# A change to a kernel

A Trainium2 kernel in Tile. Each change is traced through the code before it is run; then its result is given, and at the end why.

## The inputs

From the reference program:

~~~python
D_MODEL = 1024
BATCH = 1
SEQ = 512
DEPTH = 1
D_MIX = D_MODEL
D_CONF = D_MIX // 4
D_ATT = D_MIX // 4
D_SC = D_MIX // 4
D_POOL = D_MIX - D_CONF - D_ATT - D_SC
HEAD_DIM = 64
N_ATT_HEADS = D_ATT // HEAD_DIM
CONF_KERNEL = 31
SC_KERNEL = 3
POOL_WINDOWS = (2, 4, 8, 16)
N_POOL_GROUPS = len(POOL_WINDOWS)
POOL_GROUP_DIM = D_POOL // N_POOL_GROUPS
D_FF = 4 * D_MODEL
D_PLE = 256
Q_BLOCK = 128
EPS = 1e-6
SPLITS = (2 * D_CONF, D_ATT, D_ATT, D_ATT, N_ATT_HEADS, D_SC, D_SC, D_SC, D_POOL)
D_IN = sum(SPLITS)
SPLIT_IDX = tuple(int(s) for s in np.cumsum(SPLITS)[:-1])
HQ_A = 8
HKV_A = 2
DH_A = 64
WINDOW = 128
BLOCK_A = 128
H_B = 4
DK_B = 128
DV_B = 256
GK_RANK = 16
GATE_NORMALIZER = 16.0
CHUNK_B = 64
SUB_B = 16
D_FF_2 = 2816
CONV_W = 3
QA_W = HQ_A * DH_A
KVA_W = HKV_A * DH_A
QKB_W = H_B * DK_B
VB_W = H_B * DV_B
SPLITS_2 = (QA_W, KVA_W, KVA_W, QKB_W, QKB_W, VB_W, VB_W, GK_RANK, D_MODEL, D_MODEL)
_drawn_inputs = setup_inputs
def setup_inputs(seed=0):
    out = dict(first_inputs(seed))
    for name, value in second_inputs(seed + 1).items():
        if name != "x":
            out[name + "_2"] = value
    return out
def setup_inputs(seed=0):
    import zlib
    import numpy as np
    out = dict(_drawn_inputs(seed))
    spreads = {}
    factors = {'b_forget': 8.0,
     'conf_ln_g': 3.285,
     'conf_ln_b': 8.0,
     'pool_scale': 2.877,
     'g_ple_pre': 5.432,
     'ln_mix_g_2': 3.074,
     'q_norm_g_2': 8.0,
     'k_norm_g_2': 8.0,
     'sinks_2': 200.0,
     'b_gk_2': 7.726,
     'gla_norm_g_2': 7.176,
     'ln_ffn_g_2': 2.71,
     'conv_b_2': 8.0}
    for name, (base, spread) in spreads.items():
        noise = np.random.default_rng([zlib.crc32(name.encode()), seed]).standard_normal(out[name].shape)
        drawn = base * np.exp(spread * noise) if base else spread * noise
        out[name] = jnp.asarray(drawn.astype(out[name].dtype))
    for name, factor in factors.items():
        out[name] = (out[name] * factor).astype(out[name].dtype)
    return out
~~~

## The kernel

This version passes the check below. Parts that the changes do not touch are left out, as marked.

~~~python
import itertools
from contextlib import ExitStack
import numpy as np
import concourse.bacc as bacc
import concourse.bass as bass
import concourse.tile as tile
from concourse import mybir
from concourse.bass_utils import run_bass_kernel_spmd
F32 = mybir.dt.float32
F32R = mybir.dt.float32r
BF16 = mybir.dt.bfloat16
U8 = mybir.dt.uint8
I32 = mybir.dt.int32
AF = mybir.ActivationFunctionType
ALU = mybir.AluOpType
AX = mybir.AxisListType
P = 128
S = 512
D = 1024
KT = D // P
NB = S // P
EPS = 1e-6
NEG = -1.0e30
CONF_KERNEL = 31
POOL_WINDOWS = (2, 4, 8, 16)
D_FF = 4096
HT = D_FF // P
D_FF_2 = 2816
HT2 = D_FF_2 // P
HCUT = (0, 11, 22, 32)
LEVELS = (64, 32, 16, 8, 4, 2, 1)
Z1 = dict(conf_a=0, conf_b=256, q=512, k=768, v=1024, f=1280, sc_h=1284, sc_b=1540, sc_c=1796, pool=2052)
Z2 = dict(qa=0, ka=512, va=640, qb=768, kb=1280, vb=1792, rb=2816, gk=3840, ga=3856, gb=4880)
_PRM = [
# ... lines 35 to 40 left out
PRM = {}
# ... lines 42 to 45 left out
NPRM = _o
def _range(c, n=P):
    return tuple(range(c, c + n))
def weight_plan():
    plan = []
    def chunk(name, blocks, pool=False):
        plan.append((name, blocks, pool))
    def kouter(name, tiles, ks, per=2, pool=0):
        for n, i in enumerate(range(0, len(ks), per)):
            chunk(name, [(k, c) for k in ks[i : i + per] for c in tiles], pool and n % pool == pool - 1)
    def mtile(name, c, ks, per=8, pool=False):
        for i in range(0, len(ks), per):
            chunk(name, [(k, c) for k in ks[i : i + per]], pool)
# ... lines 59 to 75 left out
    def ple(i):
        chunk("p", [(k, _range(0, S)) for k in range(2)])
        chunk("w_ple_proj", [(k, _range(m * P)) for m in range(4 * i, 4 * i + 4) for k in range(2)])
# ... lines 79 to 93 left out
    def head(h):
        if h:
            chunk("w_in_2", [(k, _range(z["vb"] + 256 * h, 256)) for k in range(4)])
            chunk("w_in_2", [(k, _range(z["vb"] + 256 * h, 256)) for k in range(4, 8)])
        mtile("w_in_2", _range(z["qb"] + h * P), k8)
        mtile("w_in_2", _range(z["kb"] + h * P), k8)
    def gate(h):
        for m in (2 * h, 2 * h + 1):
            mtile("w_in_2", _range(z["rb"] + m * P), k8)
# ... lines 103 to 130 left out
PLAN = weight_plan()
CHUNK_COLS = [sum(len(c) for _, c in blocks) for _, blocks, _ in PLAN]
NWT = sum(CHUNK_COLS) * P
WMAX = max(CHUNK_COLS)
RAW_BUFS = 3
SPL_BUFS = 3
LOAD_AHEAD = 4
SPLIT_AHEAD = 2
class SumSq:
    def __init__(self, bd):
        self.bd, self.parts = bd, []
        self.a = None
    def add(self, src, scale=1.0, last=False, eng=None):
        bd = self.bd
        if self.a is None:
            self.a = bd.sp.tile([P, S], F32, tag="acc", name=bd.name("acc"), bufs=2)
            self.parts.append(self.a)
            bd.nc.scalar.activation(self.a, src, AF.Square, scale=scale)
            return
        q = bd.sp.tile([P, S], F32, tag="sq", name=bd.name("sq"), bufs=2)
        bd.nc.scalar.activation(q, src, AF.Square, scale=scale)
        if last:
            self.parts.append(q)
        else:
            (eng or bd.nc.vector).tensor_tensor(self.a, self.a, q, ALU.add)
class Builder:
    def __init__(self, tc, A, ctx):
        self.tc, self.nc, self.A, self.ctx = tc, tc.nc, A, ctx
        self.n = 0
        self.const = ctx.enter_context(tc.tile_pool(name="const", bufs=1))
        self.wp = ctx.enter_context(tc.tile_pool(name="wp", bufs=1))
        self.sp = ctx.enter_context(tc.tile_pool(name="sp", bufs=1))
        self.raws, self.spl = [], []
        self.wpos = 0
        self.clock, self.tasks = 0.0, []
    def name(self, s):
        self.n += 1
        return f"{s}_{self.n}"
    def load_consts(self):
        nc, A, c = self.nc, self.A, self.const
        def ld(n, shape, dt=F32):
            t = c.tile(shape, dt, name=n)
            nc.scalar.dma_start(t, A[n])
            return t
        warm = c.tile([P, 1], F32, name="warm0")
# ... lines 176 to 180 left out
        self.ones = c.tile([P, P], F32, name="ones")
        nc.vector.memset(self.ones, 1.0)
        self.eps = c.tile([P, 1], F32, name="eps")
        nc.vector.memset(self.eps, EPS)
    def load_more_consts(self):
        nc, A, c = self.nc, self.A, self.const
        def ld(n, shape, dt=F32):
            t = c.tile(shape, dt, name=n)
            nc.sync.dma_start(t, A[n])
            return t
        tmp = self.wp.tile([P, WMAX], F32, tag="raw", name="masks", bufs=RAW_BUFS)
        nc.sync.dma_start(tmp[:, :960], A["masks"])
        self.identb = c.tile([P, P], BF16, name="identb")
        nc.vector.tensor_copy(self.identb, self.ident)
        self.cmask = c.tile([P, P], BF16, name="cmask")
        nc.vector.tensor_copy(self.cmask, tmp[:, 0:128])
        self.smask = c.tile([P, 256], BF16, name="smask")
        nc.vector.tensor_copy(self.smask, tmp[:, 128:384])
        self.lmask = c.tile([P, 7 * 256 + 512], U8, name="lmask")
        for i, (o, w) in enumerate([(384 + 64 * i, 64) for i in range(7)] + [(832, 128)]):
            nc.vector.tensor_copy(
                self.lmask[:, i * 256 : i * 256 + NB * w].rearrange("p (c k) -> p c k", c=NB),
# ... lines 203 to 205 left out
        self.hconf = c.tile([P, 2 * CONF_KERNEL], F32, name="hconf")
        nc.vector.tensor_scalar(self.hconf, self.p("conf_dw"), 0.5, None, ALU.mult)
        self.hlg = c.tile([P, 2], F32, name="hlg")
        nc.vector.tensor_scalar(self.hlg, self.p("conf_ln_g"), 0.5, None, ALU.mult)
        self.hlb = c.tile([P, 2], F32, name="hlb")
        nc.vector.tensor_scalar(self.hlb, self.p("conf_ln_b"), 0.5, None, ALU.mult)
        self.hple = c.tile([P, 8], F32, name="hple")
        nc.vector.tensor_scalar(self.hple, self.p("g_ple_post"), 0.5, None, ALU.mult)
        self.gqk = c.tile([P, 1], F32, name="gqk")
        nc.vector.tensor_tensor(self.gqk, self.p("gq"), self.p("gk"), ALU.mult)
    def p(self, n, i=None, w=1):
        o, tot = PRM[n]
        if i is None:
            return self.prm[:, o : o + tot]
        return self.prm[:, o + i : o + i + w]
    def _dma(self, i):
        cols = CHUNK_COLS[i]
        off = sum(CHUNK_COLS[:i]) * P
        raw = self.wp.tile([P, WMAX], F32, tag="raw", name=f"raw{i}", bufs=RAW_BUFS)
        self.nc.sync.dma_start(
            raw[:, :cols], self.A["wst"][off : off + cols * P].rearrange("(p c) -> p c", p=P)
        )
        self.raws.append(raw)
    def _split(self, i):
        nc = self.nc
        cols = CHUNK_COLS[i]
        hi = self.wp.tile([P, WMAX], F32R, tag="whi", name=f"whi{i}", bufs=SPL_BUFS)
        lo = self.wp.tile([P, WMAX], F32R, tag="wlo", name=f"wlo{i}", bufs=SPL_BUFS)
        raw = self.raws[i]
        with self.tc.high_priority():
            nc.scalar.activation(hi[:, :cols], raw[:, :cols], AF.Copy)
            eng = nc.gpsimd if PLAN[i][2] else nc.vector
            eng.tensor_tensor(lo[:, :cols], raw[:, :cols], hi[:, :cols].bitcast(F32), ALU.subtract)
        self.spl.append((hi, lo))
    def prefetch(self):
        while len(self.raws) < min(len(PLAN), self.wpos + LOAD_AHEAD):
            self._dma(len(self.raws))
        while len(self.spl) < min(len(PLAN), self.wpos + SPLIT_AHEAD):
            self._split(len(self.spl))
    def nextw(self, ahead=True):
        i = self.wpos
        self.wpos += 1
        if ahead:
            self.prefetch()
        while len(self.raws) <= i:
            self._dma(len(self.raws))
        while len(self.spl) <= i:
            self._split(len(self.spl))
        hi, lo = self.spl[i]
        out, c = [], 0
        for _, cols in PLAN[i][1]:
            out.append((hi[:, c : c + len(cols)], lo[:, c : c + len(cols)]))
            c += len(cols)
        return out
    def spawn(self, delay, gen):
        task = [self.clock + delay, gen]
        self.tasks.append(task)
        return task
    def tick(self, us):
        self.clock += us
        for task in list(self.tasks):
            if task[0] <= self.clock:
                self._step(task)
    def _step(self, task):
        d = next(task[1], None)
        if d is None:
            self.tasks.remove(task)
        else:
            task[0] = self.clock + d
    def finish(self, task):
        while task in self.tasks:
            self._step(task)
    def mm3(self, ps, w, x, first, last, **kw):
        mm = self.nc.tensor.matmul
        (wh, wl), (xh, xl) = w, x
        mm(ps, wl, xh, start=first, stop=False, **kw)
        mm(ps, wh, xh, start=False, stop=False, **kw)
        mm(ps, wh, xl, start=False, stop=last, **kw)
    def mm3_tok(self, ps, x, w, first, last):
        mm = self.nc.tensor.matmul
        (wh, wl), (xh, xl) = w, x
        mm(ps, xh, wl, start=first, stop=False)
        mm(ps, xh, wh, start=False, stop=False)
        mm(ps, xl, wh, start=False, stop=last)
    def mm(self, *a, **k):
        self.nc.tensor.matmul(*a, **k)
    def kouter(self, nm, xs, ks=range(8), per=2):
        pss = [self.mmps() for _ in range(nm)]
        ks = list(ks)
        mm = self.nc.tensor.matmul
        for i in range(0, len(ks), per):
            w = self.nextw()
            for a, k in enumerate(ks[i : i + per]):
                first, last = i + a == 0, i + a == len(ks) - 1
                xh, xl = xs[k]
                for m in range(nm):
                    wh, wl = w[a * nm + m]
                    mm(pss[m], wl, xh, start=first, stop=False)
                    mm(pss[m], wh, xh, start=False, stop=False)
                self.tick(nm * 0.43)
                for m in range(nm):
                    wh, wl = w[a * nm + m]
                    mm(pss[m], wh, xl, start=False, stop=last)
                self.tick(nm * 0.215)
        return pss
    def mtile(self, xs, ks=range(8), per=8):
        ps = self.mmps()
        ks = list(ks)
        for i in range(0, len(ks), per):
            w = self.nextw()
            for a, k in enumerate(ks[i : i + per]):
                self.mm3(ps, w[a], xs[k], i + a == 0, i + a == len(ks) - 1)
                self.tick(0.645)
        return ps
    def split(self, src, hi, lo, scale=None):
        nc = self.nc
        h32 = hi.bitcast(F32)
        if scale is None:
            nc.scalar.activation(hi, src, AF.Copy)
            nc.vector.tensor_tensor(lo, src, h32, ALU.subtract)
        else:
            nc.scalar.activation(hi, src, AF.Copy if isinstance(scale, float) else AF.Identity, scale=scale)
            nc.vector.scalar_tensor_tensor(lo, src, scale, h32, ALU.mult, ALU.subtract)
    def rsqrt(self, r, src, scale):
        V = self.nc.vector
        w = src.shape[1]
        x, t = (self.sp.tile([P, w], F32, tag=f"nr{i}{w}", name=self.name("nr"), bufs=2) for i in "xt")
        V.tensor_scalar(x, src, scale, EPS, ALU.mult, ALU.add)
        V.tensor_scalar(r.bitcast(I32), x.bitcast(I32), -0.5, float(0x5F1FFFF9), ALU.mult, ALU.add)
        for c, d in ((-0.703952253, 0.703952253 * 2.38924456), (-0.50000016, 1.50000047)):
            V.tensor_tensor(t, r, r, ALU.mult)
            V.scalar_tensor_tensor(t, t, c, x, ALU.mult, ALU.mult)
            V.scalar_tensor_tensor(r, t, d, r, ALU.add, ALU.mult)
    def rstd_tok(self, parts, scale, sel=None, n=1, tag="rc", ptag="aux", sqrt=False):
        nc = self.nc
        sel = self.ones[:, :1] if sel is None else sel
        ps = self.aux("st", ptag)
        for i, a in enumerate(parts):
            for b in range(NB):
                self.mm(
                    ps[:, b * n : (b + 1) * n], a[:, b * P : (b + 1) * P], sel, start=(i == 0 and b == 0),
                    stop=(i == len(parts) - 1), skip_group_check=True,
                )
        r = self.sp.tile([P, NB * n], F32, tag=tag, name=self.name(tag), bufs=3)
        if sqrt:
            nc.scalar.activation(r, ps[:, : NB * n], AF.Sqrt, bias=self.eps, scale=scale)
            nc.vector.reciprocal(r, r)
        else:
            self.rsqrt(r, ps[:, : NB * n], scale)
        return r
    def bcast(self, r, ptag="aux"):
        nc = self.nc
        ps = self.aux("bc", ptag)
        dg = self.sp.tile([P, S], F32, tag="dg", name=self.name("dg"), bufs=1)
        idb = self.ident.rearrange("p (o k) -> p o k", o=1).to_broadcast([P, 2, P])
        for i in range(2):
            s = slice(i * 256, i * 256 + 256)
            rb = r[:, 2 * i : 2 * i + 2].rearrange("p (b o) -> p b o", o=1).to_broadcast([P, 2, P])
            nc.vector.tensor_tensor(dg[:, s].rearrange("p (b k) -> p b k", b=2), idb, rb, ALU.mult)
            self.mm(ps[:, s], self.ones, dg[:, s], start=True, stop=True)
        return ps
    def bcast_sb(self, r, ptag="aux"):
        ps = self.bcast(r, ptag)
        R = self.sp.tile([P, S], F32, tag="rst", name=self.name("R"), bufs=2)
        self.nc.scalar.activation(R, ps, AF.Copy)
        return R
    def rchain(self, sq, scale, ptag="aux", sqrt=False):
        self.rc = self.rstd_tok(sq.parts, scale, ptag=ptag, sqrt=sqrt)
        yield 1.2 if sqrt else 2.4
        self.R = self.bcast_sb(self.rc, ptag)
    def sumsq(self):
        return SumSq(self)
    def pair(self, pool, tag, bufs):
        hi = pool.tile([P, S], F32R, tag=tag + "h", name=self.name(tag + "h"), bufs=bufs)
        lo = pool.tile([P, S], F32R, tag=tag + "l", name=self.name(tag + "l"), bufs=bufs)
        return hi, lo
    def psum_phase(self, ctx, name, **tags):
        self.banks, self.cycle = {}, itertools.cycle(["mm"])
        for tag, bufs in tags.items():
            pool = self.tc.tile_pool(name=name + tag, bufs=bufs, space=bass.MemoryType.PSUM, reuse_waits="tile")
            self.banks[tag] = ctx.enter_context(pool)
    def aux(self, what, tag="aux"):
        return self.banks[tag].tile([P, S], F32, tag=tag, name=self.name(what))
    def mmps(self):
        return self.aux("mm", next(self.cycle))
    def post_norm(self, sq, mg, gpost, gpre, spill=None, fill=None):
        nc = self.nc
        sq2 = self.sumsq()
        xs = []
        V, SC = nc.vector, nc.scalar
        E = mybir.EngineType
        with self.tc.manual_schedule(engines={E.DVE, E.Activation, E.PE}):
            fill = fill() if fill else iter(())
            ev = [next(fill, None)]
            r = self.rstd_tok(sq.parts, 1.0 / D, ptag="sw", sqrt=True)
            ev.append(next(fill, None))
            R = self.bcast(r, "sw")
            ev += fill
            for m in range(8):
                if m < len(ev) and ev[m]:
                    ev[m]()
                V.scalar_tensor_tensor(mg[m], mg[m], gpost[:, m : m + 1], R, ALU.mult, ALU.mult)
                V.tensor_tensor(self.h[m], self.h[m], mg[m], ALU.add)
                hi, lo = self.pair(self.xp, "x", 8)
                xs.append((hi, lo))
                SC.activation(hi, self.h[m], AF.Identity, scale=self.p(gpre, m))
                if m:
                    self.lo_split(m - 1, xs, gpre)
                if spill is not None:
                    nc.sync.dma_start(spill[m], self.h[m])
            self.lo_split(7, xs, gpre)
        for m in range(8):
            sq2.add(self.h[m], eng=nc.gpsimd)
        return xs, sq2
    def lo_split(self, m, xs, gpre):
        hi, lo = xs[m]
        self.nc.vector.scalar_tensor_tensor(lo, self.h[m], self.p(gpre, m), hi.bitcast(F32), ALU.mult, ALU.subtract)
    def block1_mixer(self):
        nc, A = self.nc, self.A
        V, SC = nc.vector, nc.scalar
        hip = self.tc.high_priority
        with self.tc.tile_pool(name="m1", bufs=1) as pl, ExitStack() as ctx:
            self.psum_phase(ctx, "ps1", mm=4, lg=2, pt=1, aux=1)
            def t(tag, bufs, shape=None, dt=F32):
                return pl.tile(shape or [P, S], dt, tag=tag, name=self.name(tag), bufs=bufs)
            xs = []
            sq = self.sumsq()
            for k in range(8):
                hi, lo = self.pair(self.xp, "x", 8)
                self.split(self.h[k], hi, lo, self.p("g_mix_pre", k))
                xs.append((hi, lo))
            for k in range(8):
                sq.add(self.h[k], last=(k == 7))
            rc = self.rstd_tok(sq.parts, 1.0 / D)
            R = self.bcast_sb(rc)
            mix = [None] * 8
            pb0, pa0, pb1, pa1 = self.kouter(4, xs, per=1)
            conv = []
            for i, (pb, pa) in enumerate(((pb0, pa0), (pb1, pa1))):
                th, ga = t("s", 4), t("s", 4)
                up = t("pad", 4, [P, S + 32])
                nc.gpsimd.memset(up[:, :30], 0.0)
                with hip():
                    V.tensor_tensor(th, pb, R, ALU.mult)
                    V.tensor_tensor(ga, pa, R, ALU.mult)
                SC.activation(th, th, AF.Tanh, scale=0.5)
                V.scalar_tensor_tensor(up[:, 30 : 30 + S], th, 1.0, ga, ALU.add, ALU.mult)
                conv.append(up)
            self.load_more_consts()
            wpool = t("wpool", 1, [P, 256])
            nc.sync.dma_start(wpool, A["wpool"])
            one256 = t("one256", 1, [P, P])
            V.memset(one256, 1.0 / 256.0)
# ... lines 459 to 461 left out
            for b in range(NB):
                ps = self.mmps()[:, :260]
                for k in range(8):
                    xh, xl = xs[k]
                    self.mm3_tok(ps, (xh[:, b * P : b * P + P], xl[:, b * P : b * P + P]), w[k], k == 0, k == 7)
                with hip():
                    SC.activation(vtok[:, b, :], ps[:, :256], AF.Identity, scale=rc[:, b : b + 1])
                    V.scalar_tensor_tensor(
                        lf[:, b, :], ps[:, 256:260], rc[:, b : b + 1], self.p("b_forget", 0, 4), ALU.mult, ALU.add
# ... lines 471 to 475 left out
            lfp = t("lfp", 1, [P, NB, P])
            nc.gpsimd.memset(lfp, 0.0)
            V.scalar_tensor_tensor(lfp[:, :, 0:128:32], lf, 0.0, l1, ALU.min, ALU.subtract)
            psc = self.aux("psc")
# ... lines 480 to 545 left out
            for i in range(2):
# ... lines 547 to 574 left out
                self.mm(ps, wpool[:, i * P : (i + 1) * P], d, start=True, stop=True)
                mix[6 + i] = self.pair(pl, "mix", 4)
                self.split(ps, *mix[6 + i], self.p("pool_scale", i))
            us = []
# ... lines 579 to 586 left out
            for i in range(2):
                self.mm(pm, one256, us[i], start=(i == 0), stop=(i == 1))
            sq = self.sumsq()
            for i in range(2):
                V.tensor_tensor(us[i], us[i], pm, ALU.subtract)
                sq.add(us[i], last=(i == 1))
            Rc = self.bcast(self.rstd_tok(sq.parts, 1.0 / 256, ptag="lg"), "lg")
            ys = []
            for i in range(2):
                u = us[i]
                V.tensor_tensor(u, u, Rc, ALU.mult)
                th = t("s", 4)
                SC.activation(th, u, AF.Tanh, scale=self.hlg[:, i : i + 1], bias=self.hlb[:, i : i + 1])
                V.tensor_scalar(u, u, self.p("conf_ln_g", i), self.p("conf_ln_b", i), ALU.mult, ALU.add)
                V.scalar_tensor_tensor(th, th, 1.0, u, ALU.add, ALU.mult)
# ... lines 602 to 605 left out
            for m in range(2):
                ps = self.aux("pw", "lg")
                for k in range(2):
                    self.mm3(ps, w[2 * m + k], ys[k], k == 0, k == 1)
                mix[m] = self.pair(self.xp, "x", 8)
                self.split(ps, *mix[m])
            mg = [self.mgp.tile([P, S], F32, tag="mg", name=self.name("mg"), bufs=8) for _ in range(8)]
            sq = self.sumsq()
            def evac(m, ps):
                sq.add(ps, last=(m == 7))
                SC.activation(mg[m], ps, AF.Copy)
                if m == 4:
                    w = self.sp.tile([P, 1], F32, name="warm1")
                    SC.activation(w, mg[m][:, :1], AF.Sqrt, bias=self.eps, scale=0.0)
# ... lines 620 to 625 left out
    def block1_mlp(self, sq, mg, spill):
        nc, A = self.nc, self.A
        V, SC = nc.vector, nc.scalar
        hip = self.tc.high_priority
        with self.tc.tile_pool(name="f1", bufs=1, reuse_waits="tile") as pl, ExitStack() as ctx:
            self.cycle = itertools.cycle(["mm"] * 4 + ["gl"] * 2)
            ctx.enter_context(self.tc.manual_schedule(engines={mybir.EngineType.PE}))
            def t(tag, bufs, shape=None, dt=F32):
                return pl.tile(shape or [P, S], dt, tag=tag, name=self.name(tag), bufs=bufs)
            pe = []
            def ple_proj():
                p_ = self.nextw()
                w = self.nextw(False)
                for m in range(4):
                    ps = self.mmps()
                    for k in range(2):
                        self.mm3(ps, w[2 * m + k], p_[k], k == 0, k == 1)
                    e = t("pe", 8)
                    pe.append(e)
                    yield lambda e=e, ps=ps: SC.activation(e, ps, AF.Copy)
            xs, sq = self.post_norm(sq, mg, self.p("g_mix_post"), "g_mlp_pre", fill=ple_proj)
            mg = [self.mgp.tile([P, S], F32, tag="mg", name=self.name("mg"), bufs=8) for _ in range(8)]
            def up_evac(ps):
                a = t("s", 3)
                V.scalar_tensor_tensor(a, ps, 0.0, R, ALU.max, ALU.mult)
                SC.activation(a, a, AF.Square)
                pr = self.pair(pl, "hid", HCUT[1])
                self.split(a, *pr)
                return pr
            hid = {}
            rt = self.spawn(19.0, self.rchain(sq, 1.0 / D, "sw", True))
            pss = self.kouter(4, xs)
            pss.append(self.mtile(xs))
            self.finish(rt)
            R = self.R
            sq = self.sumsq()
            for i, ps in enumerate(pss):
                hid[i] = up_evac(ps)
            for c in range(len(HCUT) - 1):
# ... lines 665 to 668 left out
                for m in range(8):
                    ps = self.mtile(hid, ks, 6)
                    if c == 0:
                        SC.activation(mg[m], ps, AF.Copy)
                    else:
                        V.tensor_tensor(mg[m], mg[m], ps, ALU.add)
                    if c == len(HCUT) - 2:
                        sq.add(mg[m], last=(m == 7))
            xs, sq = self.post_norm(sq, mg, self.p("g_mlp_post"), "g_ple_pre", fill=ple_proj)
            rt = self.spawn(19.0, self.rchain(sq, 1.0 / D, "sw", True))
            pss = self.kouter(4, xs)
            pss.append(self.mtile(xs))
            self.finish(rt)
            R = self.R
            sq = self.sumsq()
            def gate_evac(m, ps):
                a = t("s", 3)
                V.tensor_tensor(a, ps, R, ALU.mult)
                SC.activation(a, a, AF.Tanh, scale=0.5)
                V.scalar_tensor_tensor(pe[m], a, 1.0, pe[m], ALU.add, ALU.mult)
                sq.add(pe[m], 0.5, eng=nc.gpsimd)
            for m, ps in enumerate(pss):
                gate_evac(m, ps)
            gate_evac(5, self.mtile(xs))
            st, bc = self.aux("st", "sw"), self.aux("bc", "sw")
            dg = self.sp.tile([P, S], F32, tag="dg", name=self.name("dg"), bufs=1)
            r = self.sp.tile([P, NB], F32, tag="rc", name=self.name("rc"), bufs=3)
            parts = sq.parts + [self.sp.tile([P, S], F32, tag="sq", name=self.name("sq"), bufs=2) for _ in range(2)]
            idb = self.ident.rearrange("p (o k) -> p o k", o=1).to_broadcast([P, 2, P])
            def sums(i, hf):
                for b in (2 * hf, 2 * hf + 1):
                    self.mm(
                        st[:, b : b + 1], parts[i][:, b * P : (b + 1) * P], self.ones[:, :1], start=(i == 0 and b == 0),
                        stop=(i == 2), skip_group_check=True,
                    )
            def first_sums():
                sums(0, 0)
                sums(0, 1)
                yield from ()
            def chain(hf):
                s = slice(256 * hf, 256 * hf + 256)
                sums(1, hf)
                sums(2, hf)
                rb = r[:, 2 * hf : 2 * hf + 2]
                self.rsqrt(rb, st[:, 2 * hf : 2 * hf + 2], 1.0 / D)
                V.tensor_tensor(
                    dg[:, s].rearrange("p (b k) -> p b k", b=2), idb,
                    rb.rearrange("p (b o) -> p b o", o=1).to_broadcast([P, 2, P]), ALU.mult,
                )
                yield 2.2
                self.mm(bc[:, s], self.ones, dg[:, s], start=True, stop=True)
            def norm(m, s):
                V.scalar_tensor_tensor(pe[m][:, s], pe[m][:, s], self.hple[:, m : m + 1], bc[:, s], ALU.mult, ALU.mult)
                V.tensor_tensor(self.h[m][:, s], self.h[m][:, s], pe[m][:, s], ALU.add)
                hi, lo = xs2[m]
                SC.activation(hi[:, s], self.h[m][:, s], AF.Identity, scale=self.p("ln_mix_g", m))
                V.scalar_tensor_tensor(
                    lo[:, s], self.h[m][:, s], self.p("ln_mix_g", m), hi[:, s].bitcast(F32), ALU.mult, ALU.subtract
                )
            halves = (slice(0, 256), slice(256, 512))
            self.spawn(6.0, first_sums())
            w = [self.nextw(), self.nextw()]
            last = [(m, self.mmps(), t("s", 3)) for m in (6, 7)]
            xs2 = [self.pair(self.xp, "x", 8) for _ in range(8)]
            order = ctx.enter_context(ExitStack())
            order.enter_context(self.tc.manual_schedule(engines={mybir.EngineType.DVE}))
            for hf, s in enumerate(halves):
                for m, ps, a in last:
                    for k in range(8):
                        self.mm3(ps[:, s], w[m - 6][k], [x[:, s] for x in xs[k]], k == 0, k == 7)
                        self.tick(0.323)
                    if hf and m == 7:
                        self.finish(first)
                        norm(0, halves[0])
                    V.tensor_tensor(a[:, s], ps[:, s], R[:, s], ALU.mult)
                    SC.activation(a[:, s], a[:, s], AF.Tanh, scale=0.5)
                    V.scalar_tensor_tensor(pe[m][:, s], a[:, s], 1.0, pe[m][:, s], ALU.add, ALU.mult)
                    SC.activation(parts[m - 5][:, s], pe[m][:, s], AF.Square, scale=0.5)
                task = self.spawn(2.0, chain(hf))
                if hf == 0:
                    first = task
            xs = xs2
            for m in range(1, 4):
                norm(m, halves[0])
            zqp = [self.mmps() for _ in range(4)]
            w = self.nextw() + self.nextw()
            for s in halves:
                if s is halves[1]:
                    self.finish(task)
                    for m in range(4):
                        norm(m, s)
                    for m in range(4, 8):
                        norm(m, slice(0, S))
                    order.close()
                    sq = self.sumsq()
                    for m in range(8):
                        sq.add(self.h[m], eng=nc.gpsimd)
                        nc.sync.dma_start(spill[m], self.h[m])
                for k in range(4):
                    for m in range(4):
                        self.mm3(
                            zqp[m][:, s], w[4 * k + m], [x[:, s] for x in xs[k]], k == 0 and s is halves[0], False,
                            skip_group_check=True,
                        )
                    self.tick(1.29)
            for k in (4, 6):
                w = self.nextw()
                for a in range(2):
                    for m in range(4):
                        self.mm3(zqp[m], w[4 * a + m], xs[k + a], False, k + a == 7, skip_group_check=True)
            return xs, sq, zqp
    def block2_mixer(self, xs, sq, zqp, spill):
        nc, A = self.nc, self.A
        V, SC = nc.vector, nc.scalar
        hp = self.tc.high_priority
        with ExitStack() as ctx:
            pl = ctx.enter_context(self.tc.tile_pool(name="m2", bufs=1, reuse_waits="tile"))
            self.cycle = itertools.cycle(["mm"])
            gctx = ctx.enter_context(ExitStack())
            gl = gctx.enter_context(self.tc.tile_pool(name="m2g", bufs=1, reuse_waits="tile"))
            def t(tag, dt=F32):
                return (pl if tag in "wy" else gl).tile([P, S], dt, tag=tag, name=self.name(tag), bufs=BUFS2[tag])
            def g_(tag, bufs, shape, dt=F32):
                return gl.tile(shape, dt, tag=tag, name=self.name(tag), bufs=bufs)
            def tok_group(dst, n, per):
                pss = [self.mmps()[:, :n] for _ in range(NB)]
                for i in range(0, 8, per):
                    w = self.nextw()
                    for a in range(per):
                        k = i + a
                        xh, xl = xs[k]
                        for b in range(NB):
                            s = slice(b * P, (b + 1) * P)
                            self.mm3_tok(pss[b], (xh[:, s], xl[:, s]), w[a], k == 0, k == 7)
                with hp():
                    for b in range(NB):
                        SC.activation(dst[:, b, :], pss[b], AF.Identity, scale=rc[:, b : b + 1])
            zq, zk = [t("w") for _ in range(4)], t("w")
            rc = self.rstd_tok(sq.parts, 1.0 / D, ptag="gl")
            R = self.bcast_sb(rc, "gl")
            vt = g_("vt", 1, [P, NB, 400])
            tok_group(vt, 400, 2)
            pg = self.aux("pg", "gl")
            for b in range(NB):
# ... lines 813 to 816 left out
            for x in kts:
                nc.gpsimd.memset(x, 0.0)
            pr_ = self.aux("pr_", "sw")
            for j in range(4):
                with hp():
                    V.tensor_tensor(zq[j], zqp[j], R, ALU.mult)
                sq = t("w")
                SC.activation(sq, zq[j], AF.Square)
                for n in range(NB):
                    c = n * 8 + j * 2
                    self.mm(pr_[:, c : c + 2], sq[:, n * P : (n + 1) * P], self.bsel, start=True, stop=True)
            ps = self.mtile(xs)
            with hp():
                V.tensor_tensor(zk, ps, R, ALU.mult)
            sq = t("w")
            SC.activation(sq, zk, AF.Square)
            rq = self.sp.tile([P, 32], F32, tag="rq", name="rq", bufs=1)
            self.rsqrt(rq, pr_[:, :32], 1.0 / 64)
            V.tensor_scalar(rq, rq, 0.125, None, ALU.mult)
            rk = self.rstd_tok([sq], 1.0 / 64, self.bsel, 2, "rk", "sw")
            dg = self.sp.tile([P, S], F32, tag="dg", name=self.name("dg"), bufs=1)
            pk = self.aux("pk", "sw")
            for b in range(NB):
                s = slice(b * P, (b + 1) * P)
                for g in range(2):
                    V.tensor_scalar(dg[:, g * 256 : g * 256 + P], self.ident, rk[:, 2 * b + g : 2 * b + g + 1], None, ALU.mult)
                    self.mm(pk[64 * g : 64 * g + 64, s], self.ones[:, :64], dg[:, g * 256 : g * 256 + P], start=True, stop=True)
            V.scalar_tensor_tensor(zk, zk, self.gqk, pk, ALU.mult, ALU.mult)
            ya = [t("ya") for _ in range(4)]
            def head_in(h):
                if h == 0:
                    vh = [vt[:, c, 144:400] for c in range(NB)]
                else:
                    vb = g_("vb", 2, [P, NB, 256])
                    tok_group(vb, 256, 4)
# ... lines 852 to 859 left out
                ps = self.aux("gk", "gl")
                self.mm(ps, self.wgk[:, h * P : (h + 1) * P], gkT, start=True, stop=True)
                l1 = t("gt")
                SC.activation(l1, ps, AF.Abs, bias=self.p("b_gk", h))
# ... lines 864 to 867 left out
                for c in range(NB):
                    s = slice(c * P, (c + 1) * P)
                    V.tensor_tensor_scan(b_[:, s], self.ones, l1[:, s], 0.0, ALU.mult, ALU.add)
                return q, k, b_, vh
            def gla_head(h, q, k, b, vh):
                at = t("at")
                nc.gpsimd.memset(at, 0.0)
                ps = self.aux("lv", "gl")
                for c in range(NB):
                    s = slice(c * P, (c + 1) * P)
                    self.mm(ps[:, s], k[:, s], q[:, s], start=True, stop=True)
                V.copy_predicated(at, self.lmask[:, 7 * 256 :], ps)
                for li, B in enumerate(LEVELS):
                    nb = S // (2 * B)
                    def halves(x):
                        v = x.rearrange("p (n two b) -> p n two b", two=2, b=B)
                        return v[:, :, 0, :], v[:, :, 1, :]
                    def packed(x):
                        return x.rearrange("p (n b) -> p n b", b=B)
                    b0, b1 = halves(b)
                    r = b0[:, :, B - 1 : B].to_broadcast([P, nb, B])
                    q1 = halves(q)[1]
                    eq = g_("eq", 2, [P, 256])
                    V.tensor_tensor(packed(eq), b1, r, ALU.subtract)
                    SC.activation(eq, eq, AF.Exp, scale=1.0 / 16)
                    V.tensor_tensor(packed(eq), q1, packed(eq), ALU.mult)
                    if B > 1:
                        ek, kt = g_("ek", 2, [P, 256]), kts[li % 2]
                        V.tensor_tensor(packed(ek), b0, r, ALU.subtract)
                        SC.activation(ek, ek, AF.Exp, scale=-1.0 / 16)
                        V.tensor_tensor(halves(kt)[0], halves(k)[0], packed(ek), ALU.mult)
                    else:
                        kt = k
                    ps = self.aux("lv", "gl")
                    for c in range(NB):
                        self.mm(ps[:, c * 64 : c * 64 + 64], kt[:, c * P : (c + 1) * P], eq[:, c * 64 : c * 64 + 64], start=True, stop=True)
                    V.copy_predicated(halves(at)[1], packed(self.lmask[:, li * 256 : li * 256 + 256]), packed(ps[:, :256]))
                qe = t("gt")
                SC.activation(qe, b, AF.Exp, scale=1.0 / 16)
# ... lines 907 to 950 left out
            def head_gate(h):
                for e in range(2):
                    ps = self.mtile(xs)
                    z_, th = t("gz"), t("y")
                    with hp():
                        V.tensor_tensor(z_, ps, R, ALU.mult)
                        SC.activation(th, z_, AF.Tanh, scale=0.5)
                    V.scalar_tensor_tensor(th, th, 1.0, z_, ALU.add, ALU.mult)
                    y.append(th)
# ... lines 960 to 1013 left out
            def sig_gate():
                ps = self.mtile(xs)
                g = t("w")
                with hp():
                    V.tensor_tensor(g, ps, R, ALU.mult)
                    SC.activation(g, g, AF.Tanh, scale=0.5)
                return g
# ... lines 1021 to 1053 left out
            mp = ctx.enter_context(self.tc.tile_pool(name="m2m", bufs=1, reuse_waits="tile"))
            hp2 = self.ctx.enter_context(self.tc.tile_pool(name="hp2", bufs=1, side="right", reuse_waits="tile"))
            for m in range(8):
                h = hp2.tile([P, S], F32, name=f"hb{m}")
# ... lines 1058 to 1075 left out
            def evac(m, ps):
                V.tensor_tensor(self.h[m], self.h[m], ps, ALU.add)
                pr = self.pair(self.xp, "x", 8)
                self.split(self.h[m], *pr, self.p("ln_ffn_g", m))
                xs2.append(pr)
                sq.add(self.h[m], last=(m == 7))
# ... lines 1082 to 1086 left out
    def block2_ffn(self, xs, sq):
        nc, A = self.nc, self.A
        V, SC = nc.vector, nc.scalar
        with self.tc.tile_pool(name="f2", bufs=1, reuse_waits="tile") as pl, ExitStack() as ctx:
            self.psum_phase(ctx, "ps4", mm=7, aux=1)
            def t(tag, bufs, shape=None, dt=F32):
                return pl.tile(shape or [P, S], dt, tag=tag, name=self.name(tag), bufs=bufs)
# ... lines 1094 to 1111 left out
            R = self.bcast_sb(self.rstd_tok(sq.parts, 1.0 / D))
# ... lines 1113 to 1127 left out
def build(tc, A):
    nc = tc.nc
    with ExitStack() as ctx:
        bd = Builder(tc, A, ctx)
        dr = ctx.enter_context(tc.tile_pool(name="dr", bufs=1, space=bass.MemoryType.DRAM))
        spill = [dr.tile([P, S], F32, name=f"spill{m}") for m in range(8)]
        bd.xp = ctx.enter_context(tc.tile_pool(name="xp", bufs=1))
        bd.load_consts()
        with tc.tile_pool(name="hp", bufs=1) as hp, tc.tile_pool(name="mgp", bufs=1) as bd.mgp:
            bd.h = []
            for k in range(8):
                h = hp.tile([P, S], F32, name=f"h{k}")
# ... lines 1140 to 1146 left out
        xs, sq = bd.block2_mixer(xs, sq, zqp, spill)
# ... lines 1148 to 1150 left out
def _layout(i):
    f = np.float32
    g = {k: np.asarray(v) for k, v in i.items()}
    W = {
# ... lines 1155 to 1162 left out
    for (name, blocks, _), cols in zip(PLAN, CHUNK_COLS):
# ... lines 1164 to 1169 left out
    def tiles(x):
        x = x.reshape(-1, x.shape[-1] // P, P)
        return x.transpose(2, 1, 0).reshape(P, -1)
    def rep(x):
        return np.repeat(x.reshape(1, -1), P, 0)
# ... lines 1175 to 1180 left out
    prm = dict(
# ... lines 1182 to 1186 left out
        ln_mix_g=tiles(g["ln_mix_g_2"]), gq=np.tile(g["q_norm_g_2"][0], 2)[:, None], gk=np.tile(g["k_norm_g_2"][0], 2)[:, None],
# ... lines 1188 to 1212 left out
def kernel(**inputs):
    arrays = _layout(inputs)
    nc = bacc.Bacc("TRN2", target_bir_lowering=False, num_devices=1)
    A = {n: nc.dram_tensor(n, a.shape, mybir.dt.from_np(a.dtype), kind="ExternalInput").ap() for n, a in arrays.items()}
    A["out"] = nc.dram_tensor("out", (8, P, S), F32, kind="ExternalOutput").ap()
    with tile.TileContext(nc, schedule_with_timeline_sim=True) as tc:
        build(tc, A)
    r = run_bass_kernel_spmd(nc, [arrays], core_ids=[0])
    return np.ascontiguousarray(r.results[0]["out"].reshape(1, D, S).transpose(0, 2, 1))
~~~

## The check

Each version is built for the chip and then run in the instruction-level simulator with its race detector on. The run must end, and the outputs must be finite and agree with the reference within bounds. A version can fail by a data race, a semaphore race, a deadlock, NaN or inf, wrong values, a read of memory that it has not written, or a refusal by the build. The simulator fills memory that was never written with NaN and refuses most reads of bytes that still belong to an earlier tile. Tile gives a tile its slot at its first write; tiles of one tag take their slots in the order in which the code first writes them, while other ready work may be reordered; a deadlock over slots is found when the kernel is built.

## Change 1, to the kernel above

~~~diff
--- before.py
+++ after.py
@@ -326,7 +326,7 @@
         else:
             nc.scalar.activation(hi, src, AF.Copy if isinstance(scale, float) else AF.Identity, scale=scale)
             nc.vector.scalar_tensor_tensor(lo, src, scale, h32, ALU.mult, ALU.subtract)
-    def rsqrt(self, r, src, scale):
+    def rsqrt(self, r, src, scale, between=lambda: None):
         V = self.nc.vector
         w = src.shape[1]
         x, t = (self.sp.tile([P, w], F32, tag=f"nr{i}{w}", name=self.name("nr"), bufs=2) for i in "xt")
@@ -334,8 +334,11 @@
         V.tensor_scalar(r.bitcast(I32), x.bitcast(I32), -0.5, float(0x5F1FFFF9), ALU.mult, ALU.add)
         for c, d in ((-0.703952253, 0.703952253 * 2.38924456), (-0.50000016, 1.50000047)):
             V.tensor_tensor(t, r, r, ALU.mult)
+            between()
             V.scalar_tensor_tensor(t, t, c, x, ALU.mult, ALU.mult)
+            between()
             V.scalar_tensor_tensor(r, t, d, r, ALU.add, ALU.mult)
+            between()
     def rstd_tok(self, parts, scale, sel=None, n=1, tag="rc", ptag="aux", sqrt=False):
         nc = self.nc
         sel = self.ones[:, :1] if sel is None else sel
@@ -710,73 +713,102 @@
                 sums(1, hf)
                 sums(2, hf)
                 rb = r[:, 2 * hf : 2 * hf + 2]
-                self.rsqrt(rb, st[:, 2 * hf : 2 * hf + 2], 1.0 / D)
+                self.rsqrt(rb, st[:, 2 * hf : 2 * hf + 2], 1.0 / D, between)
                 V.tensor_tensor(
                     dg[:, s].rearrange("p (b k) -> p b k", b=2), idb,
                     rb.rearrange("p (b o) -> p b o", o=1).to_broadcast([P, 2, P]), ALU.mult,
                 )
                 yield 2.2
                 self.mm(bc[:, s], self.ones, dg[:, s], start=True, stop=True)
-            def norm(m, s):
+            def upd(m, s):
                 V.scalar_tensor_tensor(pe[m][:, s], pe[m][:, s], self.hple[:, m : m + 1], bc[:, s], ALU.mult, ALU.mult)
+                between()
                 V.tensor_tensor(self.h[m][:, s], self.h[m][:, s], pe[m][:, s], ALU.add)
+                SC.activation(xs2[m][0][:, s], self.h[m][:, s], AF.Identity, scale=self.p("ln_mix_g", m))
+            def lo(m, s):
                 hi, lo = xs2[m]
-                SC.activation(hi[:, s], self.h[m][:, s], AF.Identity, scale=self.p("ln_mix_g", m))
                 V.scalar_tensor_tensor(
                     lo[:, s], self.h[m][:, s], self.p("ln_mix_g", m), hi[:, s].bitcast(F32), ALU.mult, ALU.subtract
                 )
-            halves = (slice(0, 256), slice(256, 512))
-            self.spawn(6.0, first_sums())
+            def gate_a(m, s):
+                V.tensor_tensor(last[m - 6][1][:, s], last[m - 6][0][:, s], R[:, s], ALU.mult)
+                SC.activation(last[m - 6][1][:, s], last[m - 6][1][:, s], AF.Tanh, scale=0.5)
+            def gate_b(m, s):
+                V.scalar_tensor_tensor(pe[m][:, s], last[m - 6][1][:, s], 1.0, pe[m][:, s], ALU.add, ALU.mult)
+                SC.activation(parts[m - 5][:, s], pe[m][:, s], AF.Square, scale=0.5)
+            def gate_mm(m, s):
+                for k in range(8):
+                    self.mm3(last[m - 6][0][:, s], w[m - 6][k], [x[:, s] for x in xs[k]], k == 0, k == 7)
+                    self.tick(0.323)
+            def between():
+                f = next(rest, None)
+                if f:
+                    f()
+            rest = iter(())
+            ha, hb = slice(0, 256), slice(256, 512)
+            self.spawn(5.0, first_sums())
             w = [self.nextw(), self.nextw()]
-            last = [(m, self.mmps(), t("s", 3)) for m in (6, 7)]
-            xs2 = [self.pair(self.xp, "x", 8) for _ in range(8)]
+            last = [(self.mmps(), t("s", 3)) for m in (6, 7)]
             order = ctx.enter_context(ExitStack())
             order.enter_context(self.tc.manual_schedule(engines={mybir.EngineType.DVE}))
-            for hf, s in enumerate(halves):
-                for m, ps, a in last:
-                    for k in range(8):
-                        self.mm3(ps[:, s], w[m - 6][k], [x[:, s] for x in xs[k]], k == 0, k == 7)
-                        self.tick(0.323)
-                    if hf and m == 7:
-                        self.finish(first)
-                        norm(0, halves[0])
-                    V.tensor_tensor(a[:, s], ps[:, s], R[:, s], ALU.mult)
-                    SC.activation(a[:, s], a[:, s], AF.Tanh, scale=0.5)
-                    V.scalar_tensor_tensor(pe[m][:, s], a[:, s], 1.0, pe[m][:, s], ALU.add, ALU.mult)
-                    SC.activation(parts[m - 5][:, s], pe[m][:, s], AF.Square, scale=0.5)
-                task = self.spawn(2.0, chain(hf))
-                if hf == 0:
-                    first = task
-            xs = xs2
-            for m in range(1, 4):
-                norm(m, halves[0])
+            for m in (6, 7):
+                gate_mm(m, ha)
+                gate_a(m, ha)
+                gate_b(m, ha)
+            task = self.spawn(1.3, chain(0))
+            gate_mm(6, hb)
+            gate_a(6, hb)
+            gate_mm(7, hb)
+            self.finish(task)
+            xs2 = [self.pair(self.xp, "x", 8) for _ in range(8)]
+            upd(0, ha)
+            gate_b(6, hb)
+            upd(1, ha)
+            lo(0, ha)
+            gate_a(7, hb)
+            upd(2, ha)
+            gate_b(7, hb)
+            lo(1, ha)
             zqp = [self.mmps() for _ in range(4)]
             w = self.nextw() + self.nextw()
-            for s in halves:
-                if s is halves[1]:
-                    self.finish(task)
-                    for m in range(4):
-                        norm(m, s)
-                    for m in range(4, 8):
-                        norm(m, slice(0, S))
-                    order.close()
-                    sq = self.sumsq()
-                    for m in range(8):
-                        sq.add(self.h[m], eng=nc.gpsimd)
-                        nc.sync.dma_start(spill[m], self.h[m])
-                for k in range(4):
-                    for m in range(4):
-                        self.mm3(
-                            zqp[m][:, s], w[4 * k + m], [x[:, s] for x in xs[k]], k == 0 and s is halves[0], False,
-                            skip_group_check=True,
-                        )
-                    self.tick(1.29)
+            def start(k, s):
+                for m in range(4):
+                    self.mm3(
+                        zqp[m][:, s], w[4 * k + m], [x[:, s] for x in xs2[k]], k == 0 and s is ha, False,
+                        skip_group_check=True,
+                    )
+                self.tick(1.29)
+            rest = iter([lambda: lo(2, ha), lambda: upd(3, ha), lambda: lo(3, ha)])
+            for k in range(2):
+                start(k, ha)
+            task = self.spawn(0.0, chain(1))
+            self.tick(0.0)
+            for f in rest:
+                f()
+            for k in range(2, 4):
+                start(k, ha)
+            self.finish(task)
+            upd(0, hb)
+            for m in range(1, 4):
+                upd(m, hb)
+                lo(m - 1, hb)
+            for m in range(4, 8):
+                upd(m, slice(0, S))
+                lo(m - 1, hb if m == 4 else slice(0, S))
+            lo(7, slice(0, S))
+            order.close()
+            sq = self.sumsq()
+            for m in range(8):
+                sq.add(self.h[m], eng=nc.gpsimd)
+                nc.sync.dma_start(spill[m], self.h[m])
+            for k in range(4):
+                start(k, hb)
             for k in (4, 6):
                 w = self.nextw()
                 for a in range(2):
                     for m in range(4):
-                        self.mm3(zqp[m], w[4 * a + m], xs[k + a], False, k + a == 7, skip_group_check=True)
-            return xs, sq, zqp
+                        self.mm3(zqp[m], w[4 * a + m], xs2[k + a], False, k + a == 7, skip_group_check=True)
+            return xs2, sq, zqp
     def block2_mixer(self, xs, sq, zqp, spill):
         nc, A = self.nc, self.A
         V, SC = nc.vector, nc.scalar
~~~

### Trace

1. The diff, hunk by hunk.
- Hunks 1 and 2: `rsqrt` gains the hook `between`, called after each of the three DVE ops of each Newton step, six calls in all. The default is a no-op.
- Hunk 3a: `chain` passes `between`. `norm` splits into `upd` (pe, h, hi of tag xh) and `lo` (tag xl). The gate code splits into `gate_mm`, `gate_a`, `gate_b`. `between` pulls from the iterator `rest`.
- Hunk 3b: `first_sums` delay 6.0 becomes 5.0, `chain(0)` delay 2.0 becomes 1.3. `xs2` is allocated after `finish(task)`. The DVE order inside `manual_schedule` is rearranged.
- Hunk 3c: `start(k, s)` writes `zqp` (PSUM, cycle mm/gl). The first-half starts are now written before `chain(1)`'s matmuls and before the second-half updates.

2. Clock, with the spawn of `first_sums` as 0. Each `gate_mm` ticks 8 × 0.323 = 2.584. `gate_mm(6, ha)` ends at 2.584, `gate_mm(7, ha)` at 5.168. Does `first_sums` still fire before `chain(0)`? The eighth tick of m=7 gives 5.168 ≥ 5.0, so `sums(0,0)` and `sums(0,1)` are emitted there. They read `parts[0]`, the accumulator completed by `gate_evac(5, ...)`. The single `start=True` on `st` (i=0, b=0) stays first. `sq.parts` has one entry, so `parts[1]`, `parts[2]` are the two sq tiles, matching `parts[m - 5]`.

3. `chain(0)` is due at 6.468, reached on the fifth tick of `gate_mm(6, hb)` (6.783). It reads `parts[1][:, ha]` and `parts[2][:, ha]`, both written by `gate_b(6, ha)` and `gate_b(7, ha)` earlier. `rest` is `iter(())`, so `between` does nothing. The next step is due at 8.983; `gate_mm(6, hb)` ends at 7.752, so the `bc[:, ha]` matmul is emitted on the fourth tick of `gate_mm(7, hb)` (9.044). The task is removed, and `finish` finds nothing. `bc[:, ha]` is therefore written before `upd(0, ha)`.

4. Accumulation in `last`: `ps[:, hb]` opens with `start=True`, which by the Trainium skill, PSUM — Partial Sum Buffer, clears the bits of the bank but not the data. The ha group is already closed and read by `gate_a`, so nothing accumulates onto it afterwards. The interleaved `st` and `bc` matmuls go to other live tiles, hence other banks.

5. Running `between` by hand in `chain(1)`. `spawn(0.0)` then `tick(0.0)` steps it at once. `sums(1,1)` and `sums(2,1)` read `parts[1][:, hb]` and `parts[2][:, hb]`, written by `gate_b(6, hb)` and `gate_b(7, hb)` above. `rest` is rebound in the enclosing function, which the closure sees.
- Call 1, after `t = r*r`: `lo(2, ha)`; hi of 2 came from `upd(2, ha)`.
- Call 2: `upd(3, ha)`. It emits the pe scaling, then calls `between()` itself.
- That nested call takes the third entry: `lo(3, ha)` is emitted here, before `V.tensor_tensor(self.h[m]...)` and before `SC.activation(xs2[m][0][:, s], ...)`.
- Calls 3 to 6 and `for f in rest` find the iterator empty.

6. Who writes `xs2[3][0][:, 0:256]` before `lo(3, ha)` reads `hi[:, s].bitcast(F32)`? The tile is new from `self.pair(self.xp, "x", 8)`. `upd(0..2, ha)` write only tiles 0 to 2. The one writer of hi 3 in ha is the activation at the end of `upd(3, ha)`, which is traced after the read. Dependencies follow trace order, so the read gets no producer; the activation becomes a write after that read. The read meets a tile without a first write. The xh slots (8 bufs) are all held by the old `xs` hi tiles or reused from them, so the bytes belong to an earlier tile. No later `lo(3, ha)` exists: the loop emits `lo(3, hb)` at m=4. The `h[3]` read is also the value before the update. This is a read of another tile's data on every schedule.

7. Does a deadlock over xh/xl slots come first? All 8 slots of each tag are held by the old `xs` until their last readers, the matmuls of `gate_mm(7, hb)`. PE is in manual order. Those matmuls need `w`, `xs`, the gate ops on ha and, in the middle, the `bc` matmul waiting on `dg` from `chain(0)`, whose DVE ops, like those of the gate on ha, precede every `upd`. So the old tiles are released without needing any xs2 write. `upd(0, ha)`, `lo(0, ha)` then get slots. First writes of xl run 0, 1, 2, 3; of xh 0, 1, 2, 3. No slot cycle here.

8. The premature read against its later writer: DVE `lo(3, ha)` runs, DVE adds `h[3]`, ACT writes hi 3 after both. That chain has no back edge. How the builder treats a read of a tile that has no slot yet is not stated; the Trainium skill does not say. A refusal at build is possible but not shown by the printed lines.

9. PSUM slots for `zqp`. The pools for tags mm, gl, sw are opened in lines left out, so the counts are not visible. The number and order of `mmps()` calls are unchanged. First writes of `zqp` come at `start(0, ha)`, after `gate_a(6, hb)` and `gate_a(7, hb)`, the last reads of `last`. DVE reaches those without waiting on `zqp`: `gate_a(7, hb)` needs `gate_mm(7, hb)` and the DVE ops written before it, none of which reads `zqp`. The cycle closes nowhere.

10. PE order after that: `start(0, ha)`, `start(1, ha)` need hi/lo 0 and 1, emitted earlier. `sums(·,1)` need ACT squares already emitted. `start(2, ha)` needs `lo(2, ha)`, inside `rsqrt` after the sums. The step due at +2.2 fires on the second tick (2.58), after `start(3, ha)`, so `bc[:, hb]` follows it. `upd(3, ha)` reads `bc[:, ha]` before that write; `start=True` leaves ha data intact for `upd(4..7, slice(0, S))`.

11. Bits in `zqp`: only `start(0, ha)` opens each bank; `start(0, hb)` finds hb bits clear and overwrites, then adds. k=4..7 accumulate over all columns. Weight index `4 * k + m` matches. `w` is rebound only after the last `gate_mm`.

12. Remaining coverage: `upd` covers m=0..3 in both halves and 4..7 whole; `lo` covers 0..3 hb, 4..7 whole, 0..2 ha correctly. `rsqrt` temporaries `nrx2`, `nrt2` are untouched by the inserted ops. No new space and no new operand kinds.

13. Weighing. The certain fault is step 6: the nested `between()` in `upd(3, ha)` puts `lo(3, ha)` before the write of hi 3, so it reads bytes not written under that tile. Wrong values in `zqp` would follow, but the refused read is met first. A build refusal or deadlock on the slotless tile is a lesser possibility. The forecast is a failed read of unwritten or foreign memory.

Verdict before the run: it reads memory that it has not written, or goes out of bounds (chance of passing: 3 in 100).

### Result

The version read memory that it had not written, or went out of bounds.

~~~text
RuntimeError: Attempt to read data for sbuf tensor xh_510_4795 (id: 763) accessed memory that's potentially conflicting with
  - xh_451_4337 (line 382, 
~~~

## Trying a fix

Step 6 found it. The reader `xh_510_4795` is new tile `xs2[3][0]`, counting names with `xs2[0][0]` as 504; `xh_451_4337` is old `xs[3][0]`. The message is cut after that tile's line. `upd(3, ha)` must finish before `lo(3, ha)` is pulled.

~~~diff
--- before.py
+++ after.py
@@ -723,5 +723,4 @@
             def upd(m, s):
                 V.scalar_tensor_tensor(pe[m][:, s], pe[m][:, s], self.hple[:, m : m + 1], bc[:, s], ALU.mult, ALU.mult)
-                between()
                 V.tensor_tensor(self.h[m][:, s], self.h[m][:, s], pe[m][:, s], ALU.add)
                 SC.activation(xs2[m][0][:, s], self.h[m][:, s], AF.Identity, scale=self.p("ln_mix_g", m))
~~~

Only `rsqrt` now calls `between`, so its first three calls trace `lo(2, ha)`, the whole of `upd(3, ha)` and then `lo(3, ha)`. The hi tile is written before it is read, and `start(3, ha)` gets updated values. The removed hook found `rest` empty at every other `upd`. No tile or bank is added. What remains is a fault hidden by the first; none shows in the printed order. Chance of passing: 90 in 100.

The patched version passed the check.

The run confirms that deleting the nested `between()` cures the fault; the patched version was not run on a chip. The hook in `rsqrt` keeps its six calls, and the three entries of `rest` are still interleaved there. Given up is only the pull between the two DVE ops of `upd`. The absolute 504 rests on left-out lines, but the printed calls to `name` give the same distance of 59 between the two hi tiles.

## Why change 1 failed

The rule: by the check's text, most reads must find their bytes already written under the same tile, and the printed message shows that this one is among them. Tile derives the dependencies from the order in which the code emits the instructions, so a write emitted after the read cannot supply it. In the passing kernel `norm` protected the read, because it emitted the `lo` op directly after the hi activation.

A chip would be harmed too (not run): the code never rewrites `lo` of tile 3 in columns 0 to 255, which would come from the un-updated `h[3]` and stale hi bytes, and feeds `zqp`.

The trace in hindsight. Steps 5 and 6 decided it: running `between` by hand exposed the nested call. The clock values recount correctly (5.168, 6.783, 8.983, 9.044, 2.58). Step 1 is false in its note on hunk 3c: only `start(0, ha)` and `start(1, ha)` precede the `sums` matmuls of `chain(1)`, while `start(2, ha)` and `start(3, ha)` follow them, as step 10 has it, and the earlier kernel already wrote the first-half matmuls before the second-half updates. This did not touch the verdict. The doubt of step 8 is settled: the build accepted the slotless read and the simulator refused it. Step 9 rested on PSUM pool counts in left-out lines; the patched version keeps the same `mmps()` order and passed, so no slot cycle arises there. The trace named no second fault, and the run of the patched version showed none.

To carry over. When a change interleaves work through a callback that pulls from a shared iterator, check whether a queued item itself calls the callback. Write out the emitted order and confirm that each read still comes after the write of the bytes it needs.
